# A change to a kernel

A Trainium2 kernel in raw Bass. Each change is traced through the code before it is run; then its result is given, and at the end why.

## The inputs

From the reference program:

~~~python
D_MODEL = 1024
BATCH = 1
SEQ = 1024
DEPTH = 1
EPS = 1e-6
MEM_LEN = 256
SSM_WIDTH = D_MODEL // 2
SSM_GROUP = 16
SSM_GROUPS = SSM_WIDTH // SSM_GROUP
SSM_STATE = 64
SGU_WIDTH = D_MODEL // 2
SGU_HEADS = 4
SGU_HEAD_DIM = SGU_WIDTH // SGU_HEADS
CHUNK = 128
XA_HEADS = 4
XA_HEAD_DIM = 128
XA_WIDTH = XA_HEADS * XA_HEAD_DIM
N_BRANCHES = 3
BRANCH_WIDTH = 512
IN_COLS = SSM_WIDTH + 2 * SGU_WIDTH + XA_WIDTH
N_GROUPS = 8
EXPERTS_PER_GROUP = 8
N_EXPERTS = N_GROUPS * EXPERTS_PER_GROUP
TOP_K = 2
D_FF_EXPERT = D_MODEL // 2
MOE_BLOCK = 128
kernel_name = "hybrid_s5_gmlp_memxattn_hmoe"
~~~

The reference program's inputs, by name, type and shape:

~~~text
x: float32 [1, 1024, 1024]
mem: float32 [1, 256, 1024]
g_mix: float32 [1, 1024]
g_mem: float32 [1, 1024]
w_in: float32 [1, 1024, 2048]
w_gate: float32 [1, 1024, 3072]
b_gate: float32 [1, 3072]
lam_re: float32 [1, 32, 64]
lam_im: float32 [1, 32, 64]
log_dt: float32 [1, 32]
b_re: float32 [1, 32, 64, 16]
b_im: float32 [1, 32, 64, 16]
c_re: float32 [1, 32, 16, 64]
c_im: float32 [1, 32, 16, 64]
d_skip: float32 [1, 512]
w_glu: float32 [1, 512, 1024]
b_glu: float32 [1, 1024]
g_sgu: float32 [1, 512]
w_spatial: float32 [1, 4, 128, 128]
b_spatial: float32 [1, 4, 128]
w_kv: float32 [1, 1024, 1024]
w_branch: float32 [1, 3, 512, 1024]
w_out: float32 [1, 1024, 1024]
g_ffn: float32 [1, 1024]
w_group: float32 [1, 1024, 8]
b_group: float32 [1, 8]
w_router: float32 [1, 1024, 64]
b_router: float32 [1, 64]
w1: float32 [1, 64, 1024, 512]
w3: float32 [1, 64, 1024, 512]
w2: float32 [1, 64, 512, 1024]
g_final: float32 [1024]
~~~

## The kernel

This version passes the check below. Parts that the changes do not touch are left out, as marked.

~~~python
from contextlib import ExitStack
import math
import concourse.bass as bass
from concourse import mybir
F32 = mybir.dt.float32
I32 = mybir.dt.int32
U32 = mybir.dt.uint32
ALU = mybir.AluOpType
ACT = mybir.ActivationFunctionType
AX = mybir.AxisListType
P = 128
D = 1024
KD = D // P
T = 1024
NT = T // P
HALF = 512
MEM = 256
NM = MEM // P
# ... lines 19 to 30 left out
E = NG * PER
FF = 512
CAP = 32
QUARTERS = P // CAP
SLOTS = 4
# ... lines 36 to 40 left out
FIRST = 1000
# ... lines 42 to 45 left out
TILE_PAIRS = KD // 2
# ... lines 47 to 57 left out
def bc(ap, axis, n):
    x = ap.unsqueeze(axis)
    shape = list(x.shape)
    shape[axis] = n
    return x.broadcast_to(shape)
class Steps:
    def __init__(self, eng, sem):
        self.eng, self.sem, self.base, self.n = eng, sem, 0, 0
# ... lines 66 to 75 left out
def program(nc, x, mem, g_mix, g_mem, w_in, w_gate, b_gate, lam_re, lam_im, log_dt, b_re, b_im,
# ... lines 77 to 79 left out
    with ctx:
        def sb(name, shape, dt=F32):
            return ctx.enter_context(nc.sbuf_tensor(name, shape, dt))
        def sem(name):
            return ctx.enter_context(nc.semaphore(name))
        act_bank = [ctx.enter_context(nc.psum_tensor(f"act_bank{i}", [P, 512], F32)) for i in range(4)]
        dve_bank = [ctx.enter_context(nc.psum_tensor(f"dve_bank{i}", [P, 512], F32)) for i in range(4)]
        norm_store = sb("norm_store", [P, KD * T])
        mid_store = sb("mid_store", [P, 8192])
        pair = {5: sb("unit5_6", [P, 8192]), 8: sb("unit8_9", [P, 8192])}
        unit = {n: sb(f"unit{n}", [P, 4096]) for n in (4, 7, 10)}
        for n in pair:
            unit[n], unit[n + 1] = pair[n][:, 0:4096], pair[n][:, 4096:8192]
        rows_store = sb("rows_store", [P, 4 * D])
        rows_in = [rows_store[:, D * s:D * (s + 1)] for s in range(2)]
        rows_norm = [rows_store[:, D * s:D * (s + 1)] for s in (2, 3)]
        gain_a = sb("gain_a", [P, D])
        gain_b = sb("gain_b", [P, D])
        lane_row = sb("lane_row", [P, W])
        spatialT = sb("spatialT", [P, HEADS, P])
        ident = sb("ident", [P, P])
        gate_bias = sb("gate_bias", [P, 3, KD])
        glu_bias = sb("glu_bias", [P, 2 * KW])
        sgu_gain = sb("sgu_gain", [P, KW])
        ffn_gain = sb("ffn_gain", [P, KD])
        route_bias = sb("route_bias", [P, ROUTES])
        table_mark = sb("table_mark", [P, 2])
        route_mark = sb("route_mark", [P, 1])
        meansq = sb("meansq", [P, NT + NM])
        root = sb("root", [P, NT + NM])
        var = sb("var", [P, NT + NM])
        rstd = sb("rstd", [P, NT + NM])
        consts = sb("consts", [P, 2])
        soft = sb("soft", [P, 2, 3, HEADS])
        token_id = sb("token_id", [P, NT], I32)
        no_token = sb("no_token", [CAP, 1], I32)
        table_row = sb("table_row", [P, 2, NT], I32)
        y_row = sb("y_row", [P, 2, NT], I32)
        choice_w = sb("choice_w", [P, 2, NT])
        spans = sb("spans", [1, 5, E], I32)
# ... lines 120 to 125 stand in the diff
        x_rows = [mid_store[:, D * ((i + 4) % NT):D * ((i + 4) % NT + 1)] for i in range(NT)]
        XC = mid_store[:, 0:4096].rearrange("c (g n) -> c g n", g=G)
        XC_phase = mid_store[:, 0:4096].rearrange("c (g s h) -> c s g h", g=G, s=STEP)
        XC_quad = mid_store[:, 0:4096].rearrange("c (z q n) -> c z q n", z=2, q=QUADS)
# ... lines 130 to 149 left out
        phase_tmp = [b[:, HALF * n:HALF * (n + 1)] for b in (gain_a, gain_b) for n in range(2)]
# ... lines 151 to 169 left out
        probs = [rows_norm[s][:, :].rearrange("p (h m) -> p h m", h=HEADS) for s in range(2)]
        probsT = [rows_in[s][:, :].rearrange("p (b t) -> p b t", b=8) for s in range(2)]
        glu_gate = [gain_a[:, HALF * s:HALF * (s + 1)] for s in range(2)]
# ... lines 173 to 179 left out
        gates = [b[:, HALF * n:HALF * (n + 1)] for b in rows_norm for n in range(2)]
# ... lines 181 to 188 left out
        Y1 = [gain_a[:, HALF * k:HALF * (k + 1)] for k in range(2)]
# ... lines 190 to 195 left out
        hot = unit[9][:, 2624:2624 + 2 * NT * E].rearrange("p (i c e) -> p i c e", i=NT, c=2)
        lower = unit[9][:, 3648:3776]
        ones = unit[9][:, 3776:3904]
        rev = unit[9][:, 3904:3968]
        chosen = unit[9][:, 3968:4032]
        pick_rows = unit[9][:, 0:2 * NT * E].rearrange("p (i c e) -> p i c e", i=NT, c=2)
        late = lane_row[:, :]
        exp_in, exp_out = late[:, 0:72], late[:, 72:144]
        n_units, all_ends = (late[:, 144 + E * n:144 + E * (n + 1)] for n in range(2))
# ... lines 205 to 210 stand in the diff
        pick_now = now[:, 200:328].rearrange("p (c e) -> p c e", c=2)
        gtop, gmark = now[:, 328:329], now[:, 329:330]
        penalty = now[:, 330:338]
        top, mark = now[:, 338:340], now[:, 340:342]
# ... lines 215 to 220 stand in the diff
        of_expert = by_expert[:, 8:11]
        spread_col = by_expert[:, 11:12]
        spatial_raw = mid_store[:, 0:512].rearrange("t (h s) -> t h s", h=HEADS)
        square_x = [b[:, :] for b in rows_norm]
        square_dump = now
# ... lines 226 to 228 left out
        xg = gain_b[0:CAP, :]
        xT = gain_a[:, 0:256].rearrange("p (k t) -> p k t", k=KD)
        silu_g = gain_a[:, 256:384]
        hid = gain_a[:, 384:512]
        hidT = gain_a[:, 512:640].rearrange("p (j t) -> p j t", j=QUARTERS)
        y_rows = [lane_row[:, 0:DQ], lane_row[:, DQ:2 * DQ], now[:, 0:DQ], now[:, DQ:2 * DQ]]
# ... lines 235 to 243 left out
        xf_dram = nc.dram_tensor("xf_rows", [T, D], F32, kind="Internal").ap()
        h_dram = nc.dram_tensor("h_rows", [T, D], F32, kind="Internal").ap()
        table_dram = nc.dram_tensor("expert_token_table", [E * T, 1], I32, kind="Internal").ap()
        table_of = table_dram.rearrange("(e p n) a -> e p (n a)", e=E, p=CAP)
        y_dram = nc.dram_tensor("unit_results", [UNITS * CAP, D], F32, kind="Internal").ap()
        act_filled, act_drained = sem("act_filled"), sem("act_drained")
        dve_filled, dve_drained = sem("dve_filled"), sem("dve_drained")
# ... lines 251 to 262 left out
        idx_copied = sem("idx_copied")
        tok_gathered, tok_turned, xT_ready = sem("tok_gathered"), sem("tok_turned"), sem("xT_ready")
# ... lines 265 to 280 left out
        v_normed, v_root, branch_b = sem("v_normed"), sem("v_root"), sem("branch_b")
        blended, xf_made, xf_stored = sem("blended"), sem("xf_made"), [sem(f"xf_stored{s}") for s in range(2)]
        table_cleared, routed, table_filled = sem("table_cleared"), sem("routed"), sem("table_filled")
# ... lines 284 to 290 stand in the diff
        per_slot = {n: [sem(f"{n}{s}") for s in range(SLOTS)] for n in
                    ("hid_ready", "hidT_ready", "y_ready", "y_drained", "y_stored")}
        gu_made, silu_made = sem("gu_made"), sem("silu_made")
# ... lines 294 to 347 left out
        def each_unit(eng, body, enter=None):
            with eng.Fori(0, TURNS) as t:
                for s in range(SLOTS):
                    at = bass.ds(t * SLOTS + s, 1)
# ... lines 352 to 359 left out
        def _(sp):
# ... lines 361 to 385 left out
            sp.dma_start(lane_row[:, :], bc(d_skip[0], 0, P)).then_inc(bias_loaded, 16)
# ... lines 387 to 394 left out
            sp.dma_start(route_bias[:, 0:NG], bc(b_group[0], 0, P)).then_inc(bias_loaded, 16)
            sp.dma_start(route_bias[:, NG:], bc(b_router[0], 0, P)).then_inc(bias_loaded, 16)
            sp.wait_ge(dve_drained, jobs_end(dve_jobs, "kernel"))
# ... lines 398 to 405 left out
            for i in range(NM):
                sp.dma_start(rows_in[i][:, :], mem_tiles[i]).then_inc(x_loaded[i], 16)
# ... lines 408 to 417 left out
            def gate_weights(n):
                at = (n // TILE_PAIRS) * D + 2 * P * (n % TILE_PAIRS)
                sp.dma_start(w_gate_s[n % 2], w_gate[0][:, at:at + 2 * P].rearrange("(k p) c -> p k c", p=P)
                             ).then_inc(gate_loaded[n % 2], 16)
            def branch_weights(n):
                at = 2 * P * (n % TILE_PAIRS)
# ... lines 424 to 453 left out
            for i in range(2):
                sp.dma_start(rows_in[i][:, :], x_tiles[i]).then_inc(x_loaded[i], 16)
# ... lines 456 to 460 left out
            for e in range(2):
                up, down = expert(bass.ds(e, 1))
                expert_up(up, e)
                expert_down(down, e)
                for i in range(2 + 2 * e, 4 + 2 * e):
                    sp.wait_ge(h_stored[i % 2], 16 * (i // 2))
                    sp.wait_ge(xf_made, i - 1)
                    sp.wait_ge(act_filled, job(act_jobs, "xfT", 2 * i - 3) + 1)
                    sp.dma_start(rows_in[i % 2][:, :], x_tiles[i]).then_inc(x_loaded[i % 2], 16)
            for i in range(6, NT):
                sp.wait_ge(h_stored[i % 2], 16 * (i // 2))
                sp.wait_ge(xf_made, i - 1)
                sp.wait_ge(act_filled, job(act_jobs, "xfT", 2 * i - 3) + 1)
                sp.dma_start(rows_in[i % 2][:, :], x_tiles[i]).then_inc(x_loaded[i % 2], 16)
            sp.wait_ge(dve_filled, out_job(NT - 1, 1) + 1)
            up, down = expert(bass.ds(2, 1))
            expert_up(up, 2)
            expert_down(down, 2)
            up, down = expert(bass.ds(3, 1))
            expert_up(up, 3, halves=(0,))
            for s in range(2):
                sp.wait_ge(h_stored[s], 16 * (NT // 2))
                sp.wait_ge(xf_stored[s], 16 * (NT // 2))
# ... lines 484 to 487 left out
            def refill(e, s):
                first = sp.value_load(spans[0:1, 0, bass.ds(e, 1)], min_val=0, max_val=SLOT_UNITS)
                chosen_expert = sp.value_load(spans[0:1, 4, bass.ds(e, 1)], min_val=0, max_val=E - 1)
                up, down = expert(bass.ds(chosen_expert, 1))
                sp.wait_ge(per_slot["hid_ready"][s], first)
                sp.dma_start(tokens[:, s], table_of[bass.ds(chosen_expert, 1)].rearrange("e p n -> (e p) n")
                             ).then_inc(tokens_loaded[s], 16)
                expert_up(up, s)
                sp.wait_ge(per_slot["y_ready"][s], first)
                expert_down(down, s)
            with sp.Fori(1, TURNS) as t:
                for s in range(SLOTS):
                    refill(t * SLOTS + s, s)
            last = sp.value_load(spans[0:1, 1, E - SLOTS:E - SLOTS + 1], min_val=0, max_val=SLOT_UNITS)
            sp.wait_ge(per_slot["hid_ready"][0], last)
            for i in range(NT):
                sp.dma_start(h_late[:, i], h_dram[i * P:(i + 1) * P]).then_inc(row_loaded[i], 16)
            sp.wait_ge(per_slot["y_ready"][0], last)
            sp.dma_start(final_gain, bc(g_final, 0, P)).then_inc(gain_loaded["final"], 16)
# ... lines 507 to 513 left out
        def _(pool):
# ... lines 515 to 521 left out
            nc.gpsimd.iota(token_id[:, :], [[P, NT]], base=0, channel_multiplier=1).then_inc(masks_made, 1)
            blank = now.bitcast(I32)
            nc.gpsimd.memset(no_token[:, :], T).then_inc(masks_made, 1)
            step(nc.gpsimd.memset(blank, T))
            pool.dma_start(table_dram.rearrange("(p n) a -> p (n a)", p=P), blank).then_inc(table_cleared, 16)
            def complex_mul(o, x, y, tmp):
                for dst, a, b, op in ((tmp[0], x[0], y[0], ALU.mult), (tmp[1], x[1], y[1], ALU.mult),
                                      (tmp[2], x[0], y[1], ALU.mult), (tmp[3], x[1], y[0], ALU.mult),
                                      (o[0], tmp[0], tmp[1], ALU.subtract), (o[1], tmp[2], tmp[3], ALU.add)):
# ... lines 531 to 535 left out
            for z in range(2):
                rows = (E + z * (UNITS - E) // 2) * CAP
# ... lines 538 to 571 left out
            pool.dma_start(gain_b[:, :], bc(g_mem[0], 0, P)).then_inc(gain_loaded["mem"], 16)
            pool.wait_ge(dve_drained, jobs_end(dve_jobs, "glu_a6"))
            pool.wait_ge(act_filled, jobs_end(act_jobs, "vm1"))
            pool.dma_start(spatial_raw, w_spatial[0].rearrange("h t s -> t h s")).then_inc(spatial_loaded, 16)
            pool.wait_ge(dve_drained, wT_job() + 1)
# ... lines 577 to 579 left out
            def weight_sums(raw, k, sums, signal):
# ... lines 581 to 586 left out
                nc.gpsimd.tensor_tensor(s4, a12, s2, ALU.subtract).then_inc(signal, 1)
# ... lines 588 to 623 left out
            pool.dma_start(gain_a[:, :], bc(g_ffn[0], 0, P)).then_inc(gain_loaded["ffn"], 16)
            pool.wait_ge(br_product_made, PRODUCTS * SETS)
            step(nc.gpsimd.memset(ones, 1.0))
            nc.gpsimd.affine_select(out=lower, in_=ones, compare_op=ALU.is_gt, fill=0.0, base=0,
                                    pattern=[[1, P]], channel_multiplier=-1).then_inc(masks_made, 1)
            nc.gpsimd.iota(rev, [[-1, E]], base=FIRST, channel_multiplier=0,
# ... lines 630 to 632 left out
            step(nc.gpsimd.memset(xg, 0.0))
            pool.wait_ge(table_cleared, 16)
            pool.wait_ge(masks_made, 2)
            pool.indirect_dma_start(xg, None, x[0], bass.IndirectOffsetOnAxis(ap=no_token[:, 0:1], axis=0),
                                    bounds_check=T - 1, oob_is_err=False).then_inc(tok_gathered, 16)
# ... lines 638 to 656 stand in the diff
                pool.wait_ge(tok_turned, u + 1)
                pool.nop(nofuse=True)
                pool.indirect_dma_start(xg, None, xf_dram,
                                        bass.IndirectOffsetOnAxis(ap=gather_idx[:, 0:1], axis=0),
                                        bounds_check=T - 1, oob_is_err=False).then_inc(tok_gathered, 16)
            def unit_work(c, s, u, t, first):
                column = nc.s_assert_within(c - first, 0, COLS - 1, skip_runtime_bounds_check_because=(
                    "an expert has at most T tokens"))
                gather(tokens[:, s, bass.ds(column, 1)], u)
            def expert_tokens(s, t, first):
                pool.wait_ge(tokens_loaded[s], (t + 1) * 16)
# ... lines 668 to 672 left out
            gather(no_token[:, :], units)
# ... lines 674 to 677 left out
            for i in range(NT):
                for c in range(2):
                    pool.indirect_dma_start(y_pick[i][c], None, y_dram,
                                            bass.IndirectOffsetOnAxis(ap=y_row[:, c, i:i + 1], axis=0)
                                            ).then_inc(picked[i], 16)
        @block.tensor
        def _(pe):
# ... lines 685 to 688 left out
            def dve_bank_for(n):
                if n >= 4:
                    pe.wait_ge(dve_drained, n - 3)
# ... lines 692 to 709 left out
            def v_tiles(a, b):
                for i in range(a, b):
                    pe.wait_ge(act_drained, x_job(i) + 1)
                    pe.wait_ge(dve_drained, job(dve_jobs, "x", i) + 1)
# ... lines 714 to 812 left out
            pe.wait_ge(dve_drained, jobs_end(dve_jobs, "ysT"))
# ... lines 814 to 825 left out
            for i in range(NM):
                pe.wait_ge(row_normed[i], NT // 2 + 1)
                bank = act_bank_for(job(act_jobs, "mem", i))
                turn(bank, [rows_norm[i][:, k * P:(k + 1) * P] for k in range(4)]).then_inc(act_filled, 1)
                bank = dve_bank_for(job(dve_jobs, "mem", i))
                turn(bank, [rows_norm[i][:, k * P:(k + 1) * P] for k in range(4, 8)]).then_inc(dve_filled, 1)
# ... lines 832 to 834 left out
            pe.wait_ge(dve_drained, jobs_end(dve_jobs, "mem"))
# ... lines 836 to 863 left out
            for i in range(NT):
# ... lines 865 to 877 left out
                pe.wait_ge(dve_drained, attend_job(i, 2))
# ... lines 879 to 905 left out
            for n in range(SETS):
# ... lines 907 to 937 left out
                else:
                    pe.wait_ge(dve_drained, jobs_end(dve_jobs, "attend"))
# ... lines 940 to 970 left out
            def rank(i):
# ... lines 972 to 974 left out
                for c in range(2):
                    nc.tensor.matmul(bank[:, 0:E], lower, hot[:, i, c], start=c == 0, stop=False)
                if i == NT - 1:
                    for c in range(2):
                        nc.tensor.matmul(bank[:, 0:E], ones, hot[:, i - 1, c], start=False, stop=False)
                nc.tensor.matmul(bank[:, 0:E], ones, chosen, start=False, stop=True).then_inc(dve_filled, 1)
                if i == NT - 1:
                    bank = dve_bank_for(job(dve_jobs, "counts"))
                    for c in range(2):
                        nc.tensor.matmul(bank[:, 0:E], ones, hot[:, i, c], start=c == 0, stop=False)
                        nc.tensor.matmul(bank[:, 0:E], ones, hot[:, i - 1, c], start=False, stop=False)
                    nc.tensor.matmul(bank[:, 0:E], ones, chosen, start=False, stop=True)
# ... lines 987 to 993 stand in the diff
                bank = act_bank_for(job(act_jobs, "xfT", 2 * i + n))
                turn(bank, [rows_in[i % 2][:, k * P:(k + 1) * P] for k in range(4 * n, 4 * n + 4)]
                     ).then_inc(act_filled, 1)
            def logits(i):
                if i == 0:
                    pe.wait_ge(route_scaled, 1)
# ... lines 1000 to 1007 left out
            for i in range(NT - 1):
# ... lines 1009 to 1012 left out
                if i:
                    rank(i - 1)
# ... lines 1015 to 1019 left out
            rank(NT - 2)
            turn_row(NT - 1, 1)
            logits(NT - 1)
            rank(NT - 1)
# ... lines 1024 to 1026 left out
                             ).then_inc(dve_filled, 1)
            pe.wait_ge(order_known, 1)
            bank = dve_bank_for(job(dve_jobs, "order", 1))
            for n in range(3):
# ... lines 1031 to 1040 stand in the diff
                pe.wait_ge(xT_ready, u + 1)
                pe.wait_ge(up_loaded[s], (t + 1) * UP_INC)
                for k in range(KD):
                    for h in range(QUARTERS):
                        ins = nc.tensor.matmul(
# ... lines 1046 to 1052 stand in the diff
                for j in range(QUARTERS):
                    for z in range(QUARTERS):
# ... lines 1055 to 1061 stand in the diff
            for i in range(0, NT, 2):
                pe.wait_ge(row_loaded[i], 32)
                pe.wait_ge(picked[i], 32)
                for z in range(2):
# ... lines 1066 to 1069 left out
        def _(act):
            step = Steps(act, act_step)
            act.dma_start(gain_a[:, :], bc(g_mix[0], 0, P)).then_inc(gains_loaded, 16)
# ... lines 1073 to 1075 left out
            def mean_root(src, dump, s, width=D):
                step(nc.scalar.activation(dump, src, ACT.Square, scale=width ** -0.5,
# ... lines 1078 to 1080 left out
            def drain(name, i, dst, func=ACT.Copy, width=512, shape=None, bias=None):
                drain_job(job(act_jobs, name, i), dst, func, width, shape, bias)
            def drain_job(n, dst, func=ACT.Copy, width=512, shape=None, bias=None):
# ... lines 1084 to 1090 left out
            def squares(a, b):
                for i in range(a, b):
                    act.wait_ge(row_loaded[i], 16)
                    step(nc.scalar.activation(square_x[i % 2], x_rows[i], ACT.Square, scale=D ** -0.5,
# ... lines 1095 to 1134 left out
            def gelu(q):
                for z in range(2):
                    act.wait_ge(dve_drained, job(dve_jobs, f"o{q}", z) + 1)
# ... lines 1138 to 1165 left out
            for n in range(8):
# ... lines 1167 to 1170 left out
                if n >= 2:
                    act.wait_ge(dve_drained, glu_job(dve_jobs, "glu_a", n - 2) + 1)
# ... lines 1173 to 1196 left out
            for n in range(SETS):
                sum_a, sum_e = act_bank[0], act_bank[1]
                def open_gate(c, src, m):
                    at = 2 * (n % TILE_PAIRS) + m
                    nc.scalar.activation(gates[c], src, ACT.Sigmoid, bias=gate_bias[:, n // TILE_PAIRS, at:at + 1]
# ... lines 1202 to 1205 left out
                nc.scalar.activation(gates[0], sum_a[:, :], ACT.Copy).then_inc(base_kept, 1)
                act.wait_ge(product_made, PRODUCTS * n + 2)
                nc.scalar.activation(gates[3], sum_e[:, :], ACT.Copy).then_inc(base_kept, 1)
                act.wait_ge(product_made, PRODUCTS * n + 3)
                nc.scalar.activation(gates[1], sum_a[:, :], ACT.Copy).then_inc(base_kept, 1)
# ... lines 1211 to 1220 left out
                nc.scalar.activation(mixes[0], sum_a[:, :], ACT.Copy).then_inc(br_base_kept, 1)
                act.wait_ge(br_product_made, PRODUCTS * n + 2)
                nc.scalar.activation(mixes[2], sum_e[:, :], ACT.Copy).then_inc(br_base_kept, 1)
                act.wait_ge(br_product_made, PRODUCTS * n + 3)
                nc.scalar.activation(mixes[1], sum_a[:, :], ACT.Copy).then_inc(br_base_kept, 1)
# ... lines 1226 to 1230 left out
            for i in range(NT):
                s = i % 2
                if i == NT - 1:
                    for n in range(2):
                        row_turned(i, n)
                act.wait_ge(dve_drained, out_job(i, 1) + 1)
                if i >= 2:
# ... lines 1238 to 1248 stand in the diff
                    for n in range(2):
                        row_turned(i, n)
            act.wait_ge(group_max, 1)
# ... lines 1252 to 1258 stand in the diff
            for s in range(SLOTS):
                act.sem_inc(per_slot["y_drained"][s], 1)
                act.sem_inc(per_slot["y_stored"][s], 16 * QUARTERS)
            def gate(units):
                act.wait_ge(gu_made, units)
                nc.scalar.activation(silu_g, act_bank[0][:, 0:FQ], ACT.Silu).then_inc(silu_made, 1)
            def unit_work(c, s, u, t, row_shift):
# ... lines 1266 to 1268 left out
                nc.scalar.activation(y_rows[s], y_bank[s][:, 0:DQ], ACT.Copy).then_inc(per_slot["y_drained"][s], 1)
                act.wait_ge(per_slot["y_drained"][s], c + 2)
                row = in_sequence(c, row_shift - UNITS)
                for z in range(QUARTERS):
                    act.dma_start(y_dram[bass.ds(row * CAP, CAP), z * DQ:(z + 1) * DQ],
                                  y_rows[s][z * CAP:(z + 1) * CAP]).then_inc(per_slot["y_stored"][s], 16)
            def result_rows(s, t, first):
                return act.value_load(spans[0:1, 3, bass.ds(t * SLOTS + s, 1)], min_val=0, max_val=2 * UNITS)
            gate(1)
            each_unit(act, unit_work, result_rows)
            for i in range(0, NT, 2):
                for z in range(2):
                    act.wait_ge(half_summed, i + z + 1)
                    step(nc.scalar.activation(square_out[:, z * HALF:(z + 1) * HALF], sum_bank[i // 2][z], ACT.Square,
                                              scale=D ** -0.5, accum_out=meansq[:, i:i + 1] if z else half_square))
                step(nc.scalar.activation(meansq[:, i:i + 1], meansq[:, i:i + 1], ACT.Identity, bias=half_square))
                act.wait_ge(odd_summed, i // 2 + 1)
                step(nc.scalar.activation(square_out, h_late[:, i + 1], ACT.Square, scale=D ** -0.5,
# ... lines 1287 to 1290 left out
        def _(dve):
            v = nc.vector
            step = Steps(dve, dve_step)
            def inverse_root(a, b):
                at = slice(a, b)
                step(v.tensor_scalar(var[:, at], meansq[:, at], EPS, None, ALU.add))
                step(v.reciprocal(rstd[:, at], root[:, at]))
                step(v.tensor_tensor(var[:, at], var[:, at], rstd[:, at], ALU.mult))
# ... lines 1299 to 1301 left out
            def norm(dst, src, s, gain):
                return v.scalar_tensor_tensor(out=dst, in0=src, scalar=rstd[:, s:s + 1], in1=gain,
                                              op0=ALU.mult, op1=ALU.mult)
            dve.wait_ge(gains_loaded, 16)
            def drain(name, i, emit):
                n = job(dve_jobs, name, i)
                dve.wait_ge(dve_filled, n + 1)
                return emit(dve_bank[n % 4]).then_inc(dve_drained, 1)
            def x_norms(a, b):
                for i in range(a, b):
                    norm(x_rows[i], x_rows[i], i, gain_a[:, :]).then_inc(row_normed[i % 2], 1)
# ... lines 1313 to 1331 left out
            def tt(o, a, b, op):
                step(v.tensor_tensor(o, a, b, op))
            def ts(o, a, s1, op0, s2=None, op1=None):
                step(v.tensor_scalar(o, a, s1, s2, op0, op1) if op1 is not None else v.tensor_scalar(o, a, s1, None, op0))
# ... lines 1336 to 1353 left out
            dve.wait_ge(dve_drained, job(dve_jobs, "lam") + 1)
# ... lines 1355 to 1422 left out
            v.tensor_copy(C_t[1], cbank[:, 1]).then_inc(dve_drained, 1)
            dve.wait_ge(dve_drained, job(dve_jobs, "c") + 1)
# ... lines 1425 to 1443 left out
            def rotate(q):
# ... lines 1445 to 1458 left out
                v.tensor_tensor(rot_tmp[3], ph[1], banks[0], ALU.mult).then_inc(dve_drained, 2)
                dve.wait_ge(dve_drained, n + 2)
# ... lines 1461 to 1480 left out
            def add_out(q):
                dve.wait_ge(skip_made, 2 * q + 2)
                for z in range(2):
                    n = job(dve_jobs, f"o{q}", z)
                    dve.wait_ge(dve_filled, n + 1)
                    v.tensor_tensor(XC_quad[:, z, q], XC_quad[:, z, q], dve_bank[n % 4][:, :], ALU.add
                                    ).then_inc(dve_drained, 1)
# ... lines 1488 to 1498 left out
            for i in range(NM):
                dve.wait_ge(root_made[i], 1)
                inverse_root(NT + i, NT + i + 1)
                norm(rows_norm[i][:, :], rows_in[i][:, :], NT + i, gain_b[:, :]).then_inc(row_normed[i], 1)
            dve.wait_ge(bias_loaded, 16 * N_BIAS)
            for n in range(8):
# ... lines 1505 to 1512 left out
                v.scalar_tensor_tensor(out=yT[0][:, m, z * HALF:(z + 1) * HALF], in0=dve_bank[k % 4][:, :],
                                       scalar=glu_bias[:, m:m + 1], in1=glu_gate[n % 2], op0=ALU.add, op1=ALU.mult
                                       ).then_inc(dve_drained, 1)
            dve.wait_ge(v_root, 1)
            inverse_root(0, NT)
            v.tensor_tensor(v_rows, v_rows, bc(rstd[:, 0:NT], 2, W), ALU.mult).then_inc(v_normed, 1)
# ... lines 1519 to 1527 left out
            def probabilities(i):
# ... lines 1529 to 1531 left out
                v.tensor_tensor(probs[b], probs[b], bc(soft[:, b, 2], 2, MEM), ALU.mult).then_inc(probs_made, 1)
            def drain_job(n, emit):
                dve.wait_ge(dve_filled, n + 1)
                emit(dve_bank[n % 4]).then_inc(dve_drained, 1)
            mixed = gain_b[:, 0:HALF]
            def mixing(i):
# ... lines 1538 to 1540 left out
                v.tensor_tensor(t_, dve_bank[k % 4][:, :].rearrange("p (h t) -> p h t", h=HEADS),
                                bc(sgu_gain[:, :], 2, P), ALU.mult).then_inc(dve_drained, 1)
                dve.wait_ge(dve_drained, k + 1)
# ... lines 1544 to 1601 left out
            def residual(i, z):
# ... lines 1603 to 1606 left out
                cols = slice(z * HALF, (z + 1) * HALF)
                v.tensor_tensor(rows_in[s][:, cols], dve_bank[n % 4][:, :], rows_in[s][:, cols], ALU.add
                                ).then_inc(dve_drained, 1)
            def place(i):
# ... lines 1611 to 1618 stand in the diff
                ts(block_at, block_at, ROUND, ALU.subtract, float(1 - CAP * COLS), ALU.mult)
                row_at = row_base[i % 2]
                mac(row_at, pos[:, i], float(COLS), row_at)
# ... lines 1622 to 1627 stand in the diff
            def choose(i):
                step(v.tensor_reduce(gtop, lg[:, 0:NG], AX.X, ALU.max))
                mac(trial[:, 0:NG], lg[:, 0:NG], gtop, rev[:, 0:NG], ALU.is_ge, ALU.mult)
                step(v.tensor_reduce(gmark, trial[:, 0:NG], AX.X, ALU.max))
                ts(penalty, rev[:, 0:NG], gmark, ALU.not_equal, -1e30, ALU.mult)
                tt(masked.rearrange("p (g e) -> p g e", g=NG), lg[:, NG:].rearrange("p (g e) -> p g e", g=NG),
                   bc(penalty, 2, PER), ALU.add)
                for c in range(2):
                    step(v.tensor_reduce(top[:, c:c + 1], masked, AX.X, ALU.max))
                    mac(trial, masked, top[:, c:c + 1], rev, ALU.is_ge, ALU.mult)
                    step(v.tensor_reduce(mark[:, c:c + 1], trial, AX.X, ALU.max))
                    v.tensor_scalar(hot[:, i, c], rev, mark[:, c:c + 1], None, ALU.is_equal).then_inc(hot_made, 1)
                    dve.wait_ge(hot_made, 2 * i + c + 1)
                    if c == 0:
                        mac(masked, hot[:, i, c], -3e38, masked)
                ts(exp_in[:, i * NG:(i + 1) * NG], lg[:, 0:NG], gtop, ALU.subtract)
# ... lines 1644 to 1650 stand in the diff
            ts(rev_col, id_col, -1.0, ALU.mult, float(FIRST), ALU.add)
            step(v.tensor_copy(of_expert[:, 2:3], id_col))
            def row_root(i):
# ... lines 1654 to 1659 stand in the diff
                v.scalar_tensor_tensor(out=lg, in0=dve_bank[n % 4][:, 0:ROUTES], scalar=rstd[:, i % 2:i % 2 + 1],
                                       in1=route_bias[:, :], op0=ALU.mult, op1=ALU.add).then_inc(dve_drained, 1)
                dve.wait_ge(dve_drained, n + 1)
                choose(i)
            for z in range(2):
# ... lines 1665 to 1673 stand in the diff
                route(i)
# ... lines 1675 to 1690 stand in the diff
                ts(units_, units_, ROUND, ALU.subtract, 1.0, ALU.max)
            mac(key_col, of_expert[:, 0:1], float(E), rev_col)
            mac(key_row, n_units[0:E, :], float(E), rev[0:E, :])
            v.memset(key_row[:, 0:SLOTS], 1e9).then_inc(units_known, 1)
            dve.wait_ge(units_known, 1)
            ts(lighter, key_row, key_col, ALU.is_lt)
            step(v.tensor_reduce(rank_col, lighter, AX.X, ALU.add))
            ts(spread_col, rank_col, float(LIGHT), ALU.subtract, 0.0, ALU.max)
            ts(turn_col, spread_col, SPREAD / SPREAD_OVER, ALU.mult, 0.5 / SPREAD_OVER - 0.5, ALU.add)
            ts(turn_col, turn_col, ROUND, ALU.add)
            ts(turn_col, turn_col, ROUND, ALU.subtract, -float(SPREAD_OVER), ALU.mult)
            mac(place_col, spread_col, float(SPREAD), turn_col)
            ts(rank_col, rank_col, float(LIGHT), ALU.min)
            tt(place_col, place_col, rank_col, ALU.add)
            ts(place_col, place_col, open_col, ALU.mult, base_col, ALU.add)
            ts(place_col, place_col, -1.0, ALU.mult, float(FIRST), ALU.add)
            drain("order", 0, lambda bank: v.tensor_copy(of_expert[:, 1:2], bank[0:E, 0:1]))
            v.tensor_scalar(placed, rev[0:E, :], place_col, None, ALU.is_equal).then_inc(order_known, 1)
# ... lines 1709 to 1713 left out
            for s in range(SLOTS):
                step(v.tensor_tensor_scan(end_at[:, s:E:SLOTS], ones[0:1, 0:TURNS], n_at[:, s:E:SLOTS], 0.0,
                                          ALU.mult, ALU.add))
            tt(first_at, end_at, n_at, ALU.subtract)
            step(v.tensor_tensor_scan(shift_at, ones[0:1, 0:E], n_at, 0.0, ALU.mult, ALU.add))
            tt(shift_at, shift_at, end_at, ALU.subtract)
            tt(row_at0, moved[:, 1], first_at, ALU.subtract)
            ts(row_at0, row_at0, float(UNITS), ALU.add)
            v.tensor_copy(spans[0:1, 4], moved[:, 2]).then_inc(dve_drained, 1)
            dve.wait_ge(dve_drained, n + 1)
            v.tensor_copy(spans[0:1, 0:4], in_order[:, 1:5]).then_inc(routed, 1)
            dve.wait_ge(routed, 1)
            step(v.tensor_tensor_scan(all_ends, ones[:, 0:E], n_units, 0.0, ALU.mult, ALU.add))
            tt(all_ends, all_ends, n_units, ALU.subtract)
            tt(pick_rows, hot, bc(bc(all_ends, 1, 2), 1, NT), ALU.mult)
# ... lines 1729 to 1738 left out
            def take_tokens(u):
                dve.wait_ge(tok_turned, u + 2)
# ... lines 1741 to 1753 left out
            v.tensor_copy(route_mark[:, :], choice_diag[:, NT // 2 - 1, 1, 0:1]).then_inc(diag_made, 1)
            def finish(i):
# ... lines 1756 to 1764 left out
                norm(mix_out[(i + 1) % OUTS], h_late[:, i + 1], i + 1, final_gain).then_inc(out_made[1], 1)
# ... lines 1766 to 1791 left out
~~~

## The check

Each version is built for the chip and then run in the instruction-level simulator with its race detector on. The run must end, and the outputs must be finite and agree with the reference within bounds. A version can fail by a data race, a semaphore race, a deadlock, NaN or inf, wrong values, a read of memory that it has not written, or a refusal by the build. The simulator fills memory that was never written with NaN and refuses most reads of bytes that still belong to an earlier tile.

## Change 1, to the kernel above

~~~diff
--- before.py
+++ after.py
@@ -120,6 +120,7 @@
         by_expert = sb("by_expert", [E, 12])
         tokens = sb("tokens", [CAP, SLOTS, COLS], I32)
         gather_idx = sb("gather_idx", [CAP, 1], I32)
+        first_list = sb("first_list", [CAP, 1], I32)
         nT = norm_store[:, :].rearrange("p (k t) -> p k t", k=KD)
         nT_phase = norm_store[:, :].rearrange("p (k c s) -> p k s c", k=KD, s=STEP)
         h_late = norm_store[:, :].rearrange("p (i d) -> p i d", i=NT)
@@ -205,6 +206,8 @@
         pos, base = (late[:, 400 + 16 * n:416 + 16 * n].rearrange("p (i c) -> p i c", i=NT) for n in range(2))
         gsum, den = late[:, 432:440], late[:, 440:448]
         row_of = late[:, 448:464].rearrange("p (i c) -> p i c", i=NT)
+        list_sum, list_val = late[:, 464:464 + CAP], late[:, 496:496 + NT]
+        list_key, list_mark, list_row = late[:, 504:505], late[:, 505:506], late[0:CAP, 506:507]
         now = spatialT[:, :, :].rearrange("p h t -> p (h t)")
         lg = now[:, 0:ROUTES]
         masked, trial = now[:, 72:136], now[:, 136:200]
@@ -215,6 +218,7 @@
         block_at, row_base = now[:, 342:344], [now[:, 344 + 2 * n:346 + 2 * n] for n in range(2)]
         key_row, lighter = now[0:E, 348:348 + E], now[0:E, 412:412 + E]
         placed = lighter
+        list_hot = now[:, 476:476 + CAP]
         in_order = now[0:1, 0:5 * E].rearrange("p (n e) -> p n e", n=5)
         id_col, open_col, base_col, key_col, rank_col, turn_col, place_col, rev_col = (
             by_expert[:, n:n + 1] for n in range(8))
@@ -284,7 +288,7 @@
         tile_routed, rows_picked, weighted = sem("tile_routed"), sem("rows_picked"), sem("weighted")
         tokens_loaded = [sem(f"tokens_loaded{s}") for s in range(SLOTS)]
         units_known, order_known = sem("units_known"), sem("order_known")
-        route_scaled, last_root, last_scaled = sem("route_scaled"), sem("last_root"), sem("last_scaled")
+        route_scaled, list_known, first_listed = sem("route_scaled"), sem("list_known"), sem("first_listed")
         group_max, group_sum, hot_made = sem("group_max"), sem("group_sum"), sem("hot_made")
         up_loaded = [sem(f"up_loaded{s}") for s in range(SLOTS)]
         down_loaded = [sem(f"down_loaded{s}") for s in range(SLOTS)]
@@ -638,19 +642,22 @@
             pool.wait_ge(w_loaded["route"], 32)
             nc.gpsimd.tensor_tensor(w_route, w_route, bc(ffn_gain[:, :], 2, ROUTES), ALU.mult).then_inc(route_scaled, 1)
             for i in range(NT):
-                if i == NT - 1:
-                    pool.wait_ge(last_scaled, 1)
-                    last_row = rows_norm[i % 2].rearrange("p (k q) -> p k q", k=KD)
-                    nc.gpsimd.tensor_tensor(last_row, last_row, gain_a[:, :].rearrange("p (q k) -> p k q", k=KD),
-                                            ALU.mult).then_inc(xf_made, 1)
                 pool.wait_ge(tile_routed, i + 1)
                 for c in range(2):
                     pool.indirect_dma_start(
                         table_dram, bass.IndirectOffsetOnAxis(ap=table_row[:, c, i:i + 1], axis=0),
                         token_id[:, i:i + 1], None).then_inc(table_filled, 16)
+            pool.wait_ge(first_listed, 1)
+            for s in range(2):
+                pool.wait_ge(xf_stored[s], 16 * (NT // 2))
+            pool.wait_ge(tok_gathered, 16)
+            pool.indirect_dma_start(xg, None, xf_dram, bass.IndirectOffsetOnAxis(ap=first_list[:, 0:1], axis=0),
+                                    bounds_check=T - 1, oob_is_err=False).then_inc(tok_gathered, 16)
+            step(nc.gpsimd.tensor_copy(tokens[:, 0, 0:1], no_token[:, :]))
             pool.wait_ge(routed, 1)
+            pool.wait_ge(tok_turned, 2)
             def gather(idx, u):
-                pool.wait_ge(tok_gathered, u * 16 + 16)
+                pool.wait_ge(tok_gathered, u * 16 + 32)
                 pool.nop(nofuse=True)
                 nc.gpsimd.tensor_copy(gather_idx[:, :], idx).then_inc(idx_copied, 1)
                 pool.wait_ge(idx_copied, u + 1)
@@ -987,7 +994,9 @@
                     for c in range(2):
                         nc.tensor.matmul(bank[0:E, E:E + 1], hot[:, i, c], ones[:, 0:1], start=c == 0, stop=False)
                         nc.tensor.matmul(bank[0:E, E:E + 1], hot[:, i - 1, c], ones[:, 0:1], start=False, stop=False)
-                    nc.tensor.matmul(bank[0:E, E:E + 1], chosen, ones[:, 0:1], start=False, stop=True
+                    nc.tensor.matmul(bank[0:E, E:E + 1], chosen, ones[:, 0:1], start=False, stop=True)
+                    pe.wait_ge(list_known, 1)
+                    nc.tensor.matmul(bank[0:CAP, P:P + 1], list_sum, ones[:, 0:1], start=True, stop=True
                                      ).then_inc(dve_filled, 1)
             def turn_row(i, n):
                 pe.wait_ge(dve_drained, out_job(i, n) + 1)
@@ -1031,10 +1040,9 @@
                 ins = nc.tensor.matmul(bank[0:1, n * E:(n + 1) * E], of_expert[:, n:n + 1], placed, start=True, stop=True)
             ins.then_inc(dve_filled, 1)
             pe.wait_ge(dve_drained, jobs_end(dve_jobs, "order"))
-            pe.wait_ge(routed, 1)
             pe.sem_inc(tok_turned, 1)
-            def turn_tokens(u):
-                pe.wait_ge(tok_gathered, (u + 2) * 16)
+            def turn_tokens(u, gathers):
+                pe.wait_ge(tok_gathered, (u + gathers) * 16)
                 pe.nop(nofuse=True)
                 turn(dve_bank[0], [xg[:, k * P:(k + 1) * P] for k in range(KD)], CAP).then_inc(tok_turned, 1)
             def work(c, s, u, t, first):
@@ -1046,7 +1054,7 @@
                             act_bank[0][h * CAP:(h + 1) * CAP, 0:2 * FQ].rearrange("t (w n) -> t w n", w=2), xT[:, k],
                             w13[s][:, :, k, h * FQ:(h + 1) * FQ], start=k == 0, stop=k == KD - 1)
                 ins.then_inc(gu_made, 1)
-                turn_tokens(u + 1)
+                turn_tokens(u + 1, 3)
                 pe.wait_ge(per_slot["hidT_ready"][s], c + 1)
                 pe.wait_ge(down_loaded[s], (t + 1) * 16)
                 pe.wait_ge(per_slot["y_drained"][s], c + 1)
@@ -1055,7 +1063,8 @@
                         ins = nc.tensor.matmul(y_bank[s][z * CAP:(z + 1) * CAP, 0:DQ], hidT[:, j],
                                                w2s[s][:, j, z * DQ:(z + 1) * DQ], start=j == 0, stop=j == QUARTERS - 1)
                 ins.then_inc(per_slot["y_ready"][s], 1)
-            turn_tokens(0)
+            turn_tokens(0, 2)
+            pe.wait_ge(routed, 1)
             each_unit(pe, work)
             pe.sem_inc(gu_made, 1)
             pe.wait_ge(diag_made, 1)
@@ -1238,11 +1247,6 @@
                     act.wait_ge(xf_stored[s], 16 * (i // 2))
                 act.dma_start(h_dram[i * P:(i + 1) * P], rows_in[s][:, :]).then_inc(h_stored[s], 16)
                 mean_root(rows_in[s][:, :], rows_norm[s][:, :], s)
-                if i == NT - 1:
-                    act.wait_ge(last_root, 1)
-                    nc.scalar.activation(rows_norm[s].rearrange("p (k q) -> p k q", k=KD),
-                                         rows_in[s].rearrange("p (q k) -> p k q", k=KD), ACT.Copy,
-                                         scale=rstd[:, s:s + 1]).then_inc(last_scaled, 1)
                 act.wait_ge(xf_made, i + 1)
                 act.dma_start(xf_dram[i * P:(i + 1) * P], rows_norm[s][:, :]).then_inc(xf_stored[s], 16)
                 if i < NT - 1:
@@ -1252,7 +1256,8 @@
             nc.scalar.activation(exp_out, exp_in, ACT.Exp).then_inc(group_sum, 1)
             act.wait_ge(table_filled, 16 * 2 * NT)
             for s in range(SLOTS):
-                act.dma_start(tokens[:, s], table_of[s]).then_inc(tokens_loaded[s], 16)
+                at = 0 if s else 1
+                act.dma_start(tokens[:, s, at:], table_of[s][:, at:]).then_inc(tokens_loaded[s], 16)
             act.wait_ge(routed, 1)
             act.wait_ge(weighted, 1)
             step(nc.scalar.activation(table_mark[:, 0:1], consts[:, 0:1], ACT.Silu))
@@ -1611,8 +1616,7 @@
                 n = rank_job(i)
                 dve.wait_ge(dve_filled, n + 1)
                 rank = dve_bank[n % 4][:, 0:E]
-                v.tensor_tensor(pick_now, hot[:, i], bc(rank, 1, 2), ALU.mult).then_inc(dve_drained, 1)
-                dve.wait_ge(dve_drained, n + 1)
+                tt(pick_now, hot[:, i], bc(rank, 1, 2), ALU.mult)
                 step(v.tensor_reduce(pos[:, i], pick_now, AX.X, ALU.add))
                 ts(block_at, pos[:, i], CAP / 2 - 0.5, ALU.subtract, 1.0 / CAP, ALU.mult)
                 ts(block_at, block_at, ROUND, ALU.add)
@@ -1622,6 +1626,12 @@
                 tt(row_at, row_at, block_at, ALU.add)
                 v.tensor_copy(table_row[:, :, i], row_at).then_inc(tile_routed, 1)
                 dve.wait_ge(tile_routed, i + 1)
+                v.tensor_scalar(list_key, rank[:, 0:1], -1.0, float(FIRST), ALU.mult, ALU.add).then_inc(dve_drained, 1)
+                dve.wait_ge(dve_drained, n + 1)
+                tt(list_mark, hot[:, i, 0, 0:1], hot[:, i, 1, 0:1], ALU.add)
+                tt(list_key, list_key, list_mark, ALU.mult)
+                ts(list_hot, rev[:, 0:CAP], list_key, ALU.is_equal, list_val[:, i:i + 1], ALU.mult)
+                tt(list_sum, list_sum, list_hot, ALU.add)
                 if i < NT - 2:
                     for c in range(2):
                         tt(chosen, chosen, hot[:, i, c], ALU.add)
@@ -1644,7 +1654,10 @@
                 tt(exp_in[:, 64 + i:65 + i], top[:, 1:2], top[:, 0:1], ALU.subtract)
                 ts(row_base[i % 2], mark, -float(T), ALU.mult, float(T * FIRST), ALU.add)
             step(v.memset(chosen, 0.0))
+            step(v.memset(list_sum, 0.0))
             dve.wait_ge(masks_made, 5)
+            step(v.tensor_copy(list_val, token_id[:, :]))
+            ts(list_val, list_val, float(T), ALU.subtract)
             ts(base_col, id_col, float(SLOTS), ALU.min)
             ts(open_col, id_col, float(SLOTS - 1), ALU.subtract, 0.0, ALU.max)
             ts(open_col, open_col, 1.0, ALU.min)
@@ -1654,6 +1667,10 @@
                 s = i % 2
                 dve.wait_ge(root_made[s], 2 + i // 2)
                 inverse_root(s, s + 1)
+            def row_gain(i):
+                norm(rows_norm[i % 2].rearrange("p (k q) -> p k q", k=KD),
+                     rows_in[i % 2].rearrange("p (q k) -> p k q", k=KD), i % 2,
+                     gain_a[:, :].rearrange("p (q k) -> p k q", k=KD)).then_inc(xf_made, 1)
             def route(i):
                 n = logits_job(i)
                 dve.wait_ge(dve_filled, n + 1)
@@ -1665,9 +1682,7 @@
                 residual(0, z)
             for i in range(NT - 1):
                 row_root(i)
-                norm(rows_norm[i % 2].rearrange("p (k q) -> p k q", k=KD),
-                     rows_in[i % 2].rearrange("p (q k) -> p k q", k=KD), i % 2,
-                     gain_a[:, :].rearrange("p (q k) -> p k q", k=KD)).then_inc(xf_made, 1)
+                row_gain(i)
                 residual(i + 1, 0)
                 if i:
                     place(i - 1)
@@ -1675,16 +1690,19 @@
                 residual(i + 1, 1)
             place(NT - 2)
             row_root(NT - 1)
-            v.tensor_copy(route_mark[:, :], rstd[:, 1:2]).then_inc(last_root, 1)
             route(NT - 1)
             v.tensor_copy(route_mark[:, :], exp_in[:, 71:72]).then_inc(group_max, 1)
+            row_gain(NT - 1)
             place(NT - 1)
+            v.tensor_copy(route_mark[:, :], list_sum[:, 0:1]).then_inc(list_known, 1)
             n = job(dve_jobs, "counts")
             dve.wait_ge(dve_filled, n + 1)
             bank = dve_bank[n % 4]
+            ts(list_row, bank[0:CAP, P:P + 1], float(T), ALU.add)
             ts(of_expert[:, 0:1], bank[0:E, E:E + 1], CAP / 2 - 0.5, ALU.add, 1.0 / CAP, ALU.mult)
             v.tensor_scalar(n_units, bank[:, 0:E], CAP / 2 - 0.5, 1.0 / CAP, ALU.add, ALU.mult
                             ).then_inc(dve_drained, 1)
+            v.tensor_copy(first_list[:, :], list_row).then_inc(first_listed, 1)
             dve.wait_ge(dve_drained, n + 1)
             for units_ in (of_expert[:, 0:1], n_units):
                 ts(units_, units_, ROUND, ALU.add)
~~~

### Trace

1. The hunks, in order.
   - New SBUF `first_list` [32,1] I32.
   - `late` views: `list_sum` 464:496, `list_val` 496:504, `list_key` 504, `list_mark` 505, `list_row` 506 on 32 partitions.
   - `list_hot` = `now` 476:508.
   - Semaphores `last_root`, `last_scaled` become `list_known`, `first_listed`.
   - Pool: last-row multiply removed; a gather by `first_list` into `xg` added; `tokens[:,0,0:1]` set to `no_token`; waits `tok_turned` 2 and `u*16+32`.
   - PE: extra matmul into `bank[0:CAP, P:P+1]`; `routed` wait moved behind `turn_tokens(0, 2)`; later turns use 3.
   - ACT: last scaling removed; slot 0 token load starts at column 1.
   - DVE: `place` releases its bank later and builds the list; `list_sum`, `list_val` set up; `row_gain(NT-1)` after `route(NT-1)`; `list_row`, `first_list` formed.

2. Do the new views overlap live bytes? `row_of` ends at 464, and `y_rows[1]` = `lane_row[:, DQ:2 * DQ]` with DQ = 256 shows that `lane_row` reaches 512; 507 is within it. In `now`, `lighter` is 412:476, so 476:508 does not overlap it. ACT writes `y_rows` only after unit matmuls that depend on the list gather, hence after `first_listed` and after PE read `list_sum`.

3. Is `lane_row` free when DVE runs `memset(list_sum, 0.0)`? Its printed load is `d_skip`, and `add_out` on DVE waits `skip_made, 2 * q + 2` earlier in its stream. Any other use lies in omitted lines. `list_val` copies `token_id` behind `masks_made, 5`; the first `masks_made` increment belongs to that iota. `rev` is also under that wait, as far as the printed count shows.

4. Does the list hold the right tokens? For a token of expert 0 with rank r, `list_key` = 1000 − r. `rev[:,0:CAP]` is 1000, 999, ..., 969, so only r < 32 matches slot r. A token that did not choose expert 0 has mark 0, key 0 and no match. The value is token − 1024; the column sum through `ones` plus 1024 gives the token, or 1024 for an empty slot, which `bounds_check=T - 1` skips. The table places rank r at row r·COLS + block·(1 − 32·COLS), so block 0 has p = r, column 0: the same layout. All numbers are small integers, exact in fp32.

5. Bank release in `place`: `rank` is read by the stepped `tt` and then by the `list_key` op, which carries the sole `dve_drained` increment, followed by `dve.wait_ge(dve_drained, n + 1)`. One increment per job is kept, with no other drain between. The two pointer scalars in `list_hot` are both fp32 [P,1], and only one tensor operand is in PSUM per instruction.

6. Tile 0, a middle tile and tile 7: `list_sum` is zeroed once, then each `tt` is stepped. For i = 7, `list_known` follows the last step, by a copy that reads `list_sum`. PE waits for it inside `rank(7)`, after the rank matmul has already raised `dve_filled`. DVE's `place(7)` needs only that rank fill, so there is no cycle.

7. The counts bank now holds three groups: columns 0:64, 64 and 128. The third has `start=True`. By the Trainium skill's PSUM page this clears written-bits over the bank in the quadrants written, not data; the first two groups have stopped and no later matmul accumulates there, so they survive. The increment sits on the last matmul, and matmuls complete in program order. DVE reads `bank[0:CAP, P:P+1]` through a stepped `ts` before the `n_units` op increments `dve_drained`. `list_row` is complete before the `first_list` copy.

8. The removed last-row chain. ACT and Pool no longer wait `last_root` and `last_scaled`. `row_gain(7)` raises `xf_made` to 8, which ACT awaits before storing. It needs `route(7)`, hence logits(7), hence ACT's `row_turned(7, n)`. ACT issues those at the top of i = 7, before waiting `xf_made`. Could ACT still be storing tile 5 from `rows_norm[1]`? ACT waits `xf_stored[s], 16 * (i // 2)` = 48, then dumps the squares there before the root that `row_root(7)` awaits. `rstd[:,1:2]` is not rewritten in between. The gain is read from `gain_a` before DVE reaches `take_tokens`.

9. Pool's list gather: `first_listed` orders `first_list`; `xf_stored` 64 on both parities covers all eight rows of `xf_dram`; `tok_gathered` 16 means the blank gather has landed. `xg` was zeroed, so empty rows stay zero. The DMA then brings the count to 32.

10. Counts at the first trips. PE increments `tok_turned` to 1 after the order drains; `turn_tokens(0, 2)` waits 32 and raises it to 2. Pool waits `routed`, then `tok_turned` 2, so gather(0), whose indices are all 1024, cannot write `xg` under the transpose. It waits 32, then brings 48. gather(1) waits `tok_gathered` 48 and `tok_turned` 2, bringing 64; `turn_tokens(1, 3)` waits 64. At the end, gather(units) brings (units+3)·16, and the last turn waits exactly that. No two gathers are in flight together, so no increment mix arises. Each `gather_idx` rewrite waits for the preceding gather.

11. Does moving PE's `routed` wait expose `dve_bank[0]`? `pe.wait_ge(dve_drained, jobs_end(dve_jobs, "order"))` remains ahead. The last drain increment is on the copy from `moved[:, 2]`; `moved[:, 1]` was read by a stepped op before it. What follows reads SBUF `in_order`. `take_tokens` comes later in DVE order, and `routed` is still awaited before unit work. DVE raises `routed` without needing `tok_turned` in the printed lines, so Pool's `routed` wait is met.

12. `tokens[:,0,0:1]` is written by Pool under `step`; ACT writes columns 1:, disjoint. Unit 0 is slot 0, turn 0, expert 0, which `base_col` and `open_col`, both 0 for it, and the minimum of one unit keep in front. The later SP refill of slot 0 waits `hid_ready[0]`, which is downstream of the gathers that read the column. Expert 0's units beyond the first use columns 1 and up, loaded normally.

13. `tokens[:, s, at:]` and `table_of[s][:, at:]` are both [32,31] for slot 0. Semaphore count is unchanged; `first_list` adds four bytes per partition.

14. Nothing in the printed lines breaks. The riskiest new access is the early gather into `xg` against the transpose and gather(0); `pool.wait_ge(tok_turned, 2)` closes it. Residual doubt is in omitted users of `lane_row` and omitted waits on `tok_gathered`. The forecast is a pass.

Verdict before the run: it passes the check (chance of passing: 82 in 100).

### Result

The version failed with a data race.

~~~text
RaceCondition: Single-core race (core 0)
WRITE(tokens) without proper synchronization with prior op READ(tokens) which is Pool instruction #289, but this WRITE is only synchronized with Pool instructions through #270. The current op is SDMA packets on HWDGE queue of SP (qSPDynamicHW) engines 0,1,2,3,4,5,6,7,8,9,10,11,12,13,14,15 (#98 on engine 0).
Prior Instruction I-1122 :  PL TensorCopy out=[dt.int32@gather_idx_set:[[1, 32], [1, 1]]] in=[dt.int32@tokens_set:R[Pool_tmp_1127][[128, 32], [1, 1]]]  update:S[idx_copied]++1
Current Instruction I-253 :  SP DMACopy out=[dt.int32@tokens_set:[[128, 32], [1, 32]], R64[SP_bcreg0_lo:SP_bcreg0_hi]] in=[dt.int32@expert_token_table_set:R[SP_tmp_251][[32, 32], [1, 32]], R64[SP_bcreg0_lo:SP_bcreg0_hi]] queue=qSPDynamicHW mode=Copy oob_is_err=True cce_op=AluOpType.bypass single_packet=False ant_dge_precooked=True  update:S[tokens_loaded0]+=16
~~~

## Trying a fix

SP's refill DMA, marked by `tokens_loaded0`, overwrites `tokens` while ordered only through Pool #270; Pool #289 is a `gather_idx` copy reading `tokens`. `refill` waits `hid_ready[0]` for `first`, which is 1 when expert 0 has one unit. Formerly `turn_tokens(0)` waited for 32, hence gather(0). The added `first_list` gather now supplies 32 and `turn_tokens(0, 2)` accepts it, so unit 0's hid no longer implies gather(0), which brings 48. Step 12 assumed that it did. The placeholder write to `tokens[:, 0, 0:1]` and slot 0's first load lost the same edge. SP must see gather(0)'s copy complete: `idx_copied` 1 covers all three through Pool's order and its `tokens_loaded` wait. Waiting on SP leaves the early first unit alone. Later units still wait (u+3)·16, their own gather.

~~~diff
--- before.py
+++ after.py
@@ -500,4 +500,5 @@
                 sp.wait_ge(per_slot["y_ready"][s], first)
                 expert_down(down, s)
+            sp.wait_ge(idx_copied, 1)
             with sp.Fori(1, TURNS) as t:
                 for s in range(SLOTS):
~~~

Every refill now follows the placeholder write, slot 0's first load and gather(0)'s read. Pool waits for `idx_copied` 1 before it can raise the count to 2, so the new wait has no uncounted increment racing it. Gather(0) needs the first token load, `routed` and `tok_turned` 2, none of which needs a refill in the printed lines, so no cycle appears. What remains is a second fault hidden by the first, likely in a left-out wait. Chance of passing: 85 in 100.

The patched version passed the check.

The run confirms that the added wait removes the reported race and that no second fault shows in this check; the patched version was not run on a chip. It cures the fault: the refill is now ordered behind the read itself. It gives up only the overlap of the first slot 0 refill, with the `expert_up` behind it, and gather(0)'s copy. The cover for the placeholder write and the first load was not tested alone. The placeholder write is new with the change, so it never had the edge that the first load lost. That the first load is covered also rests on left-out lines, where Pool must run the `tokens_loaded` wait of `expert_tokens` ahead of `gather(0)`.

## Why change 1 failed

The deciding rule, from the code and the message: a write into a buffer must be ordered after each earlier read and write of those bytes; between Pool's copy and SP's DMA only a chain of waits can do that. A semaphore of a later consumer serves only while that consumer itself depends on the read. Before the change unit 0 did depend on it, so `hid_ready[0]` carried the order to SP; with `first` of 2 or more, a later unit's gather still does.

For the reported pair the code suggests no wrong value: unit 0 is already transposed, and `gather(1)` fetches every valid row of its own list. The `no_token` copy and ACT's slot 0 load differ: landing late, they would corrupt the refilled tokens. What a chip would do was not run.

The trace in hindsight. Step 12 is wrong: "The later SP refill of slot 0 waits `hid_ready[0]`, which is downstream of the gathers that read the column." Step 10's own counts refute it for unit 0: its transpose waits for 32, `gather(0)` brings 48, and the next printed PE wait on `tok_gathered` (64) stands after the increment of `gu_made`. Setting `first` = 1 in `sp.wait_ge(per_slot["hid_ready"][s], first)` would have shown that no printed wait leads from `gather(0)`'s copy to SP.

Step 12 also checked ACT's load only for disjointness from Pool's column 0 write. It did not ask what orders either of them before the refill, which writes all 32 columns. Step 14 ranked the wrong buffer first: `xg` was closed by `tok_turned` 2, while the lost order was on `tokens`. Its sentence "Nothing in the printed lines breaks." falls with step 12. The printed lines sufficed to raise the doubt, though the increment of `hid_ready` and SP's lines 484 to 487 are left out. The patched version adds the one missing edge and keeps the early first unit.

To carry over. When a change lets the first trip take its data from another source but keeps the old read as a dummy, check every refill of that buffer: a consumer's semaphore that used to imply the read was done may no longer do so for that trip.
